# A change to a kernel

A Trainium2 kernel in Tile. Each change is traced through the code before it is run; then its result is given, and at the end why.

## The inputs

From the reference program:

~~~python
D_MODEL = 1024
BATCH = 1
SEQ = 2048
DEPTH = 1
CONV_WIDTH = D_MODEL // 2
CONV_K = 3
RWKV_WIDTH = D_MODEL - CONV_WIDTH
HEAD_SIZE = 64
RWKV_HEADS = RWKV_WIDTH // HEAD_SIZE
D_DECAY_LORA = 64
D_AAA_LORA = 64
D_GATE_LORA = 128
D_FF = -(-8 * D_MODEL // (3 * 256)) * 256
N_MOD = 6
DEEPNORM_ALPHA = (2.0 * DEPTH) ** 0.25
DEEPNORM_BETA = (8.0 * DEPTH) ** -0.25
LN_EPS = 1e-5
GN_EPS = 64e-5
N_CONV_COLS = 3 * CONV_WIDTH
N_SHIFT_COLS = 3 * RWKV_WIDTH + D_DECAY_LORA + D_AAA_LORA + D_GATE_LORA
N_IN_COLS = N_CONV_COLS + N_SHIFT_COLS
kernel_name = "hymba_conv_rwkv7_deepnorm_adaln"
_drawn_inputs = setup_inputs
def setup_inputs(seed: int = 0) -> dict:
    key = jax.random.key(seed)
    ks = jax.random.split(key, 24)
    def nrm(k, shape, scale):
        return jax.random.normal(k, shape, jnp.float32) * scale
    L, D = DEPTH, D_MODEL
    return {
        "x": nrm(ks[0], (BATCH, SEQ, D), 1.0),
        "c": nrm(ks[1], (BATCH, D), 1.0),
        "w_mod": nrm(ks[2], (L, D, N_MOD * D), 0.1 * D ** -0.5),
        "b_mod": nrm(ks[3], (L, N_MOD * D), 0.02),
        "w_in": nrm(ks[4], (L, D, N_IN_COLS), D ** -0.5),
        "conv_w": nrm(ks[5], (L, CONV_K, CONV_WIDTH), CONV_K ** -0.5),
        "mu_shift": jax.random.uniform(ks[6], (L, N_SHIFT_COLS), jnp.float32),
        "w0": jax.random.uniform(ks[7], (L, RWKV_WIDTH), jnp.float32, -5.0, -1.0),
        "w_decay_up": nrm(ks[8], (L, D_DECAY_LORA, RWKV_WIDTH), 0.1 * D_DECAY_LORA ** -0.5),
        "a0": nrm(ks[9], (L, RWKV_WIDTH), 0.1),
        "a_up": nrm(ks[10], (L, D_AAA_LORA, RWKV_WIDTH), 0.1 * D_AAA_LORA ** -0.5),
        "g_up": nrm(ks[11], (L, D_GATE_LORA, RWKV_WIDTH), D_GATE_LORA ** -0.5),
        "k_k": 0.85 + nrm(ks[12], (L, RWKV_WIDTH), 0.02),
        "k_a": 1.0 + nrm(ks[13], (L, RWKV_WIDTH), 0.02),
        "r_k": nrm(ks[14], (L, RWKV_HEADS, HEAD_SIZE), 0.1),
        "lnx_g": 1.0 + nrm(ks[15], (L, RWKV_WIDTH), 0.02),
        "lnx_b": nrm(ks[16], (L, RWKV_WIDTH), 0.02),
        "w_out": nrm(ks[17], (L, D, D), DEEPNORM_BETA * D ** -0.5),
        "ln1_g": 1.0 + nrm(ks[18], (L, D), 0.02),
        "ln1_b": nrm(ks[19], (L, D), 0.02),
        "w_ffn_in": nrm(ks[20], (L, D, 2 * D_FF), D ** -0.5),
        "w_ffn_out": nrm(ks[21], (L, D_FF, D), DEEPNORM_BETA * D_FF ** -0.5),
        "ln2_g": 1.0 + nrm(ks[22], (L, D), 0.02),
        "ln2_b": nrm(ks[23], (L, D), 0.02),
    }
def setup_inputs(seed=0):
    import zlib
    import numpy as np
    out = dict(_drawn_inputs(seed))
    spreads = {}
    factors = {'w_decay_up': 8.0,
     'a0': 7.069,
     'a_up': 7.212,
     'k_k': 32.986,
     'k_a': 8.0,
     'lnx_g': 23.344,
     'lnx_b': 24.348,
     'ln1_g': 2.793,
     'ln1_b': 2.72,
     'ln2_g': 7.95,
     'ln2_b': 8.219}
    for name, (base, spread) in spreads.items():
        noise = np.random.default_rng([zlib.crc32(name.encode()), seed]).standard_normal(out[name].shape)
        drawn = base * np.exp(spread * noise) if base else spread * noise
        out[name] = __import__('jax').numpy.asarray(drawn.astype(out[name].dtype))
    for name, factor in factors.items():
        out[name] = (out[name] * factor).astype(out[name].dtype)
    return out
~~~

## The kernel

This version passes the check below. Parts that the changes do not touch are left out, as marked.

~~~python
import collections
import functools
import itertools
import math
from contextlib import ExitStack
import concourse.bass as bass
import concourse.tile as tile
from concourse import mybir
from concourse._compat import with_exitstack
F32 = mybir.dt.float32
F32R = mybir.dt.float32r
AF = mybir.ActivationFunctionType
ALU = mybir.AluOpType
AX = mybir.AxisListType
PSUM = bass.MemoryType.PSUM
DRAM = bass.MemoryType.DRAM
P = 128
D = 1024
KT = D // P
S = 2048
DFF = 2816
FT = DFF // P
FK = FT // 2
FFS = [k + h * FK for k in range(FK) for h in range(2)]
NQ = 4
QT = S // NQ
C = 64
NC_Q = QT // C
NHP = 4
HB = 16
HT = 1024
FB = 2
MMB, RBB = 3, 2
ORDER = (
# ... lines 35 to 39 left out
FIRST = 8
AHEAD = 3
MOD_AT = {(0, 3): (2,), (1, 0): (3,), (1, 1): (4,), (1, 2): (5,)}
D_SS, D_B, D_SC, D_PQ, D_U, D_S, D_X, D_PT, D_G = 3.5, 6.0, 4.0, 34.0, 1.7, 1.85, 1.2, 12.0, 2.5
MM = 0.216
ALPHA = 2.0 ** 0.25
LN_EPS = 1e-5
GN_EPS = 64e-5
KAPPA = 0.5 * math.exp(-0.5)
V_W0, V_A0, V_KK, V_KA, V_RK, V_LG, V_LB = 0, 4, 8, 12, 16, 20, 24
V_MU = 28
V_CW = 42
V_LN1G, V_LN1B = 54, 62
V_BMOD = 70
NV = 118
K_ID, K_BLK, K_MASK, K_RST = 0, 128, 256, 512
NK = 1024
class Interleave:
    def __init__(self):
        self.now, self.tasks = 0.0, []
    def spawn(self, task):
        self.tasks.append([self.now, None, task])
    def side(self):
        for t in self.tasks:
            if t[0] <= self.now and (t[1] is None or t[1]()):
                try:
                    cost, wait, *cond = next(t[2])
                except StopIteration:
                    self.tasks.remove(t)
                    return True
                self.now += cost
                t[0], t[1] = self.now + wait, cond[0] if cond else None
                return True
        return False
    def __call__(self, stream):
        more = True
        while more or self.tasks:
            if self.side():
                continue
            cost = next(stream, 0) if more else None
            if cost == 0:
                more = False
            elif cost is not None:
                self.now += cost
            elif self.tasks and not self.side():
                self.now = min(t[0] for t in self.tasks if t[0] > self.now)
@with_exitstack
def kernel_body(
    ctx: ExitStack,
    tc: tile.TileContext,
    xT: bass.AP,
# ... lines 91 to 100 left out
    wfo: bass.AP,
    rows: bass.AP,
    cst: bass.AP,
    ginit: bass.AP,
    out: bass.AP,
    dbg=None,
):
    nc = tc.nc
    act, dve, pool, pe = nc.scalar, nc.vector, nc.gpsimd, nc.tensor
    load = nc.sync.dma_start
    const = ctx.enter_context(tc.tile_pool(name="const", bufs=1))
    dram = ctx.enter_context(tc.tile_pool(name="dram", bufs=1, space=DRAM))
    psum = ctx.enter_context(tc.tile_pool(name="psum", bufs=1, space=PSUM))
    yT = dram.tile([KT, P, S], F32, name="yT")
    h2d = dram.tile([KT, P, S], F32, name="h2d")
    xhd = dram.tile([S, D], F32, name="xhd")
    gtd = dram.tile([D], F32, name="gtd")
    fd = dram.tile([S // HT, 7, FK, P, 512], F32, name="fd")
    vecs = const.tile([P, NV], F32, name="vecs")
    load(out=vecs, in_=vec)
    cs = const.tile([P, KT], F32, name="cs")
    load(out=cs, in_=cT)
    kst = const.tile([P, NK], F32, name="kst")
# ... lines 124 to 127 left out
    ones = const.tile([P, P], F32, name="ones")
    dve.memset(ones, 1.0)
    nhalf = const.tile([P, 16], F32, name="nhalf")
    dve.memset(nhalf, -0.5)
    pmod = const.tile([P, 40], F32, name="pmod")
    sh1, sc1p, gt1p, sh2, sc2 = (pmod[:, 8 * i:8 * i + 8] for i in range(5))
    s_c = const.tile([P, KT], F32, name="s_c")
    th_c = const.tile([P, KT], F32, name="th_c")
# ... lines 136 to 138 left out
    def mm_tile(name):
        return psum.tile([P, 512], F32, tag="mm", name=name, bufs=MMB)
    def mod_sum(j, acc):
        for kt in range(KT):
            for n in range(2):
                ns = slice(n * 512, (n + 1) * 512)
                w = lnp.tile([P, 512], F32, tag="xr", name=f"wm{j}_{kt}_{n}", bufs=2)
                load(out=w, in_=wmod2[j - 2, kt, :, ns])
                if kt == 0:
                    dve.tensor_scalar(acc[:, ns], w, s_c[:, 0:1], None, ALU.mult)
                else:
                    dve.scalar_tensor_tensor(out=acc[:, ns], in0=w, scalar=s_c[:, kt:kt + 1], in1=acc[:, ns],
                                             op0=ALU.mult, op1=ALU.add)
    def mod_cols(j, acc):
        ps = mm_tile(f"psm{j}")
        for n in range(KT):
            pe.matmul(ps[:, n:n + 1], acc[:, n * P:(n + 1) * P], ones[:, 0:1], start=True, stop=True)
        dve.tensor_tensor(out=pmod[:, j * 8:j * 8 + 8], in0=ps[:, :KT],
                          in1=vecs[:, V_BMOD + j * 8:V_BMOD + j * 8 + 8], op=ALU.add)
    def mod_row(acc, bpool):
        for n in range(2):
            ns = slice(n * 512, (n + 1) * 512)
            ps = mm_tile(f"psm5_{n}")
            pe.matmul(ps, ones, acc[:, ns], start=True, stop=True)
            br = bpool.tile([1, 512], F32, tag="cg", name=f"br{n}", bufs=1)
            load(out=br, in_=rows[4, ns].unsqueeze(0))
            dve.scalar_tensor_tensor(out=br, in0=ps[0:1, :], scalar=1.0, in1=br, op0=ALU.add, op1=ALU.add)
            load(out=gtd[ns].unsqueeze(0), in_=br)
    def split(hi, lo, raw, lo_eng=None):
        act.copy(out=hi, in_=raw)
        (lo_eng or pool).tensor_sub(lo, raw, hi)
    def mm3(ps, lh, ll, rh, rl, start, stop):
        pe.matmul(ps, lh, rh, start=start, stop=False)
        pe.matmul(ps, lh, rl, start=False, stop=False)
        pe.matmul(ps, ll, rh, start=False, stop=stop)
    wp = ctx.enter_context(tc.tile_pool(name="wp", bufs=1))
    hp_ = ctx.enter_context(tc.tile_pool(name="hp", bufs=1))
    lnp = ctx.enter_context(tc.tile_pool(name="lnp", bufs=1))
    s2 = const.tile([P, 8], F32, name="s2")
    b2 = const.tile([P, 8], F32, name="b2")
    def f512(tag, name, bufs, dt=F32):
        return wp.tile([P, 512], dt, tag=tag, name=name, bufs=bufs)
    def half_weight(src, name):
        raw = f512("raw", "r" + name, 3)
        load(out=raw, in_=src)
        wh = f512("wh", "h" + name, 4, F32R)
        wl = f512("wl", "l" + name, 4, F32R)
        split(wh, wl, raw)
        return wh, wl
    def dense(mov, *tiles):
        pss = [mm_tile("d" + name) for _, name in tiles]
        for h in range(2):
            ws = [half_weight(w[:, 4 * h:4 * h + 4, :].rearrange("p k c -> p (k c)"), f"{name}_{h}")
                  for w, name in tiles]
            for k in range(4):
                kk, ks = 4 * h + k, slice(k * P, (k + 1) * P)
                for ps, (wh, wl) in zip(pss, ws):
                    for i, (l, r) in enumerate(((wh, mov[kk][0]), (wh, mov[kk][1]), (wl, mov[kk][0]))):
                        pe.matmul(ps, l[:, ks], r, start=kk == 0 and i == 0, stop=kk == KT - 1 and i == 2)
                        yield MM
        return pss
    def hpair(name):
        return [hp_.tile([P, QT], F32R, tag="hT", name=name + x, bufs=HB) for x in "hl"]
    def temp(name):
        return hp_.tile([P, 512], F32, tag="hT", name=name, bufs=HB)
    def norm_stats(z, u):
        st = lnp.tile([P, 2, 6], F32, tag="st", name="st" + u, bufs=2)
        for n in range(2):
            dve.bn_stats(out=st[:, n, :], in_=z[:, n * 512:(n + 1) * 512])
        return norm_scale(st, u)
    def norm_scale(st, u):
        mv = lnp.tile([P, 2], F32, tag="mv", name="mv" + u, bufs=2)
        dve.bn_aggr(out=mv, in_=st)
        rs = lnp.tile([P, 2], F32, tag="rs", name="rs" + u, bufs=2)
        pool.tensor_scalar(rs[:, 0:1], mv[:, 1:2], LN_EPS, None, ALU.add)
        pool.tensor_tensor(out=rs[:, 0:1], in0=rs[:, 0:1], in1=nhalf[:, 0:1], op=ALU.pow)
        dve.scalar_tensor_tensor(out=rs[:, 1:2], in0=mv[:, 0:1], scalar=-1.0, in1=rs[:, 0:1],
                                 op0=ALU.mult, op1=ALU.mult)
        return rs
    def out_proj(q, spawn):
        qs = slice(q * QT, (q + 1) * QT)
        ys = []
        for k in range(KT):
            raw = lnp.tile([P, QT], F32, tag="xr", name=f"yr{q}_{k}", bufs=2)
            load(out=raw, in_=yT[k, :, qs])
            hi, lo = hpair(f"y{q}_{k}")
            split(hi, lo, raw, dve)
            ys.append((hi, lo))
        xz = lnp.tile([P, 4, D], F32, tag="xz", name=f"xz{q}", bufs=1)
        load(out=xz, in_=x[qs, :].rearrange("(a p) d -> p a d", p=P))
        def add(n, mt):
            yield 0, 1.2
            pst = psum.tile([P, 4, P], F32, tag="rb", bufs=RBB, name=f"mtt{q}_{n}")
            for a in range(4):
                pe.transpose(pst[:, a, :], mt[:, a * P:(a + 1) * P], ident)
            xs = xz[:, :, n * P:(n + 1) * P]
            dve.scalar_tensor_tensor(out=xs, in0=xs, scalar=ALPHA, in1=pst, op0=ALU.mult, op1=ALU.add)
            yield 0.45, 0
        def norm():
            yield 0, 3.0
            for a in range(4):
                z = xz[:, a, :]
                rs = norm_stats(z, f"a{q}_{a}")
                act.activation(z, z, AF.Identity, scale=rs[:, 0:1], bias=rs[:, 1:2])
                t0 = q * QT + a * P
                load(out=xhd[t0:t0 + P, :], in_=z)
                hb = lnp.tile([P, KT, P], F32, tag="hb", name=f"hb{q}_{a}", bufs=1)
                yield 0, 5.0 if a else 7.0
                for n in range(2):
                    ps = psum.tile([P, 4, P], F32, tag="rb", bufs=RBB, name=f"ht{q}_{a}_{n}")
                    for i in range(4):
                        k = 4 * n + i
                        pe.transpose(ps[:, i, :], z[:, k * P:(k + 1) * P], ident)
                    for i in range(4):
                        k = 4 * n + i
                        act.activation(hb[:, k, :], ps[:, i, :], AF.Identity, scale=s2[:, k:k + 1],
                                       bias=b2[:, k:k + 1])
                    yield 0.45, 1.0
                load(out=h2d[:, :, t0:t0 + P].rearrange("k p t -> p k t"), in_=hb)
        for ns in ((0, 1), (2,), (3,), (4,), (5,), (6, 7)):
            pss = yield from dense(ys, *((wout[n], f"o{q}_{n}") for n in ns))
            for n, ps in zip(ns, pss):
                mt = lnp.tile([P, QT], F32, tag="mt", name=f"mt{q}_{n}", bufs=1)
                act.activation(mt, ps, AF.Identity, scale=gt1p[:, n:n + 1])
                spawn(add(n, mt))
        spawn(norm())
    with ExitStack() as ph1:
        rw = ph1.enter_context(tc.tile_pool(name="rw", bufs=1))
        dsc = ph1.enter_context(tc.tile_pool(name="dsc", bufs=1, space=DRAM))
        def first_mods():
            macc = lnp.tile([P, 4, D], F32, tag="xz", name="macc0", bufs=1)
            slots = (("ST", 2, rw), ("ST", 2, rw), ("Ns", 1, rw), ("BK", 1, rw), ("VS", 2, rw), ("VS", 2, rw),
                     ("hb", 1, lnp))
            def loads():
                for i in range(2 * KT):
                    if i < 3:
                        w = macc[:, 1 + i, :]
                    else:
                        tag, bufs, pool_ = slots[(i - 3) % len(slots)]
                        w = pool_.tile([P, KT * P], F32, tag=tag, name=f"wm0_{i}", bufs=bufs)
                    load(out=w, in_=wmod1[1 - i % 2, i // 2])
                    yield w
            left = loads()
            ws = [next(left) for _ in range(4)]
            yield
            for n in range(KT):
                ws += itertools.islice(left, max(0, FIRST - len(ws)))
                ps = mm_tile(f"psm0_{n}")
                acc = macc[:, 0, n * P:(n + 1) * P]
                for j in (1, 0):
                    w = ws.pop(0)
                    acc = macc[:, 0, n * P:(n + 1) * P] if j else rw.tile([P, P], F32, tag="Xs", name=f"acc{n}", bufs=2)
                    for kt in range(KT):
# ... lines 292 to 294 left out
                        elif kt == 0:
                            dve.tensor_scalar(acc, wk, sk, None, ALU.mult)
                        else:
                            dve.scalar_tensor_tensor(out=acc, in0=wk, scalar=sk, in1=acc, op0=ALU.mult, op1=ALU.add)
                    if j or n % 2:
# ... lines 300 to 309 left out
        omu = rw.tile([P, 14], F32, name="omu")
        dve.tensor_scalar(omu, vecs[:, V_MU:V_MU + 14], -1.0, 1.0, ALU.mult, ALU.add)
        mu = vecs[:, V_MU:V_MU + 14]
        hvec = rw.tile([P, 24], F32, name="hvec")
# ... lines 314 to 321 left out
        uph = rw.tile([P, 512], F32R, name="uph")
        upl = rw.tile([P, 512], F32R, name="upl")
        gu = rw.tile([P, 512], F32, name="gu")
        carry = rw.tile([P, 14], F32, name="carry")
        dve.memset(carry, 0.0)
        zcar = rw.tile([P, 4, 2], F32, name="zcar")
        dve.memset(zcar, 0.0)
        Sst = [rw.tile([P, C], F32, name=f"Sst{i}") for i in range(NHP)]
        for i in range(NHP):
            pool.memset(Sst[i], 0.0)
        Az = rw.tile([P, NC_Q, 2, C], F32, name="Az")
        pool.memset(Az, 0.0)
        Rzs = [rw.tile([P, NC_Q, 2, C], F32, name=f"Rz{i}") for i in range(2)]
        for i in range(2):
            pool.memset(Rzs[i], 0.0)
        Gfs = [rw.tile([P, NC_Q, C], F32, name=f"Gf{i}") for i in range(2)]
        Gds = [dsc.tile([4, NC_Q, 32, 32], F32, name=f"Gd{i}") for i in range(2)]
        for i in range(2):
            pool.memset(Gfs[i], 0.0)
        def late_loads():
            load(out=kst, in_=cst)
            raw = f512("raw", "upraw", 3)
            load(out=raw, in_=wup)
            split(uph, upl, raw)
            load(out=gu, in_=gup)
            for i in range(2):
                load(out=Gds[i].rearrange("b c s t -> (b c s) t").rearrange("(p a) t -> p (a t)", p=P),
                     in_=Gfs[i][:, 0:4, :])
        def t2k(tag, name, bufs=1, dt=F32):
            return rw.tile([P, QT], dt, tag=tag, name=name, bufs=bufs)
        def shifted(ps, i, o):
            a = t2k("A", "A", 1)
            act.activation(a, ps, AF.Identity, scale=omu[:, i:i + 1])
            m = mu[:, i:i + 1]
            dve.scalar_tensor_tensor(out=o[:, 1:QT], in0=ps[:, 0:QT - 1], scalar=m, in1=a[:, 1:QT],
                                     op0=ALU.mult, op1=ALU.add)
            dve.scalar_tensor_tensor(out=o[:, 0:1], in0=carry[:, i:i + 1], scalar=m, in1=a[:, 0:1],
                                     op0=ALU.mult, op1=ALU.add)
            act.copy(out=carry[:, i:i + 1], in_=ps[:, QT - 1:QT])
        def c3(ap):
            return ap.rearrange("p (c t) -> p c t", t=C)
        def unit(n, q, hp, r, kx, vx, lo):
            u = f"{q}_{hp}"
            th, tl, sg = lo
            def until(what, i):
                return lambda: i < 0 or (what, i) in done
# ... lines 368 to 389 left out
            pss = psum.tile([P, NC_Q], F32, tag="rb", bufs=RBB, name="ss" + u)
# ... lines 391 to 394 left out
            rn2 = rw.tile([P, NC_Q], F32, tag="rn2", name="rn2" + u, bufs=3)
# ... lines 396 to 400 left out
            BK = rw.tile([P, NC_Q, 2 * C], F32, tag="BK", name="BK" + u, bufs=1)
# ... lines 402 to 417 left out
            Pc = rw.tile([P, NC_Q, C + 1], F32, tag="Pc", name="Pc" + u, bufs=2)
# ... lines 419 to 426 left out
            VS = rw.tile([P, 2, NC_Q + 1, C], F32, tag="VS", name="VS" + u, bufs=2)
            for c4 in range(NC_Q // 4):
                ps = psum.tile([P, 4, P], F32, tag="rb", bufs=RBB, name=f"pv{u}_{c4}")
# ... lines 430 to 436 left out
            def slot(h, c):
                return NC_Q if h == 0 and c == 0 else c
            ST = rw.tile([P, NC_Q, 2, 2, C], F32, tag="ST", name="ST" + u, bufs=2)
            for c2 in range(NC_Q // 2):
                ps = psum.tile([P, 2, 2, 2, C], F32, tag="rb", bufs=RBB, name=f"sc{u}_{c2}")
                for ci in range(2):
                    c = 2 * c2 + ci
                    for i, z in enumerate((Az, Rz)):
                        pe.matmul(ps[:, ci, i].rearrange("p h t -> p (h t)"), BK[:, c, :],
                                  z[:, c].rearrange("p h t -> p (h t)"), start=True, stop=True)
# ... lines 447 to 452 left out
            for c4 in range(NC_Q // 4):
                BT = rw.tile([P, 4, 2 * C], F32, tag="BT", name=f"BT{u}_{c4}", bufs=4)
                BTs.append(BT)
                ps = psum.tile([P, 4, P], F32, tag="rb", bufs=RBB, name=f"bt{u}_{c4}")
# ... lines 457 to 462 left out
            Np = rw.tile([P, NC_Q, C], F32, tag="Np", name="Np" + u, bufs=1)
# ... lines 464 to 471 left out
            Nd = dsc.tile([4, NC_Q, 32, 32], F32, tag="Nd", name="Nd" + u, bufs=2)
# ... lines 473 to 477 left out
            Ns = rw.tile([P, 1024], F32, tag="Ns", name="Ns" + u, bufs=1)
# ... lines 479 to 481 left out
            G = rw.tile([P, 384], F32, tag="G", name="G" + u, bufs=1)
# ... lines 483 to 485 left out
            prs = [rw.tile([P, 512], F32, tag="pr", name=f"pr{u}_{i}", bufs=2) for i in range(2)]
            def dots(*terms):
                vs = []
                for pr, (_, i0, i1) in zip(prs, terms):
                    shape = list(i0.shape)[1:]
                    v = pr[:, :math.prod(shape)]
                    v = v.rearrange("p (j k) -> p j k", k=shape[-1]) if len(shape) == 2 else \
                        v.rearrange("p (j t k) -> p j t k", k=shape[-1], t=shape[1])
                    dve.tensor_tensor(out=v, in0=i0, in1=i1, op=ALU.mult)
                    vs.append(v)
                for v, (o, _, _) in zip(vs, terms):
                    dve.tensor_reduce(out=o, in_=v, axis=AX.X, op=ALU.add)
# ... lines 498 to 501 left out
            T = rw.tile([P, 4, 16], F32, tag="T", name="T" + u, bufs=1)
# ... lines 503 to 512 left out
            GT = rw.tile([P, NC_Q, 32], F32, tag="G", name="GT" + u, bufs=1)
            dve.transpose(out=GT, in_=Gf[:, :, 0:32])
            yield 0, D_PQ
            Q = rw.tile([P, NC_Q, 32], F32, tag="pr", name="Q" + u, bufs=2)
            psq = psum.tile([P, NC_Q, 32], F32, tag="sv", name="pq" + u, bufs=1)
# ... lines 518 to 526 left out
            psg = psum.tile([P, NC_Q, 32], F32, tag="sv", name="pg" + u, bufs=1)
# ... lines 528 to 541 left out
            psY = psum.tile([P, NC_Q // 2, 2, C], F32, tag="y", name="y" + u, bufs=1)
            for c in range(NC_Q):
                psX = psum.tile([P, C], F32, tag="ch", name=f"x{u}_{c}", bufs=1)
                for h in range(2):
                    pe.matmul(psX[h * 64:h * 64 + 64, :], ST[:, c, 0, h, :], VS[:, h, slot(h, c), :], start=True, stop=True)
                Xs = rw.tile([P, C], F32, tag="Xs", name=f"xs{u}_{c}", bufs=2)
                dve.tensor_copy(Xs, psX)
                VU = rw.tile([P, 2, C], F32, tag="VU", name=f"VU{u}_{c}", bufs=4)
# ... lines 550 to 552 left out
                psU = psum.tile([P, C], F32, tag="ch", name=f"u{u}_{c}", bufs=1)
# ... lines 554 to 558 left out
                SP = rw.tile([P, C], F32, tag="SP", name=f"sp{u}_{c}", bufs=2)
# ... lines 560 to 563 left out
                psS = psum.tile([P, C], F32, tag="ch", name=f"s{u}_{c}", bufs=1)
# ... lines 565 to 585 left out
            ms = rw.tile([P, NC_Q], F32, tag="ms", name="ms" + u, bufs=2)
            dve.tensor_reduce(out=ms, in_=y8, axis=AX.X, op=ALU.add)
            pool.tensor_scalar(ms, ms, -1.0 / C, None, ALU.mult)
            yc = rw.tile([P, NC_Q, C], F32, tag="yc", name="yc" + u, bufs=1)
            dve.tensor_tensor(out=yc, in0=y8, in1=ms.unsqueeze(2).to_broadcast([P, NC_Q, C]), op=ALU.add)
            ysq = rw.tile([P, NC_Q, C], F32, tag="yo", name="ysq" + u, bufs=1)
            act.activation(ysq, yc, AF.Square)
            vs = rw.tile([P, NC_Q], F32, tag="vs", name="vs" + u, bufs=2)
# ... lines 594 to 598 left out
            psT = psum.tile([P, 4, P], F32, tag="sv", name="pt" + u, bufs=1)
# ... lines 600 to 606 left out
            psG = psum.tile([P, 512], F32, tag="sv", name="g" + u, bufs=1)
# ... lines 608 to 613 left out
        def conv(q, g, hT):
            psc, = yield from dense(hT, (win[4 + g], f"{q}_{4 + g}"))
            cg = t2k("cg", f"cg{q}_{g}")
            act.copy(out=cg, in_=psc)
            psu, = yield from dense(hT, (win[8 + g], f"{q}_{8 + g}"))
            z = rw.tile([P, QT + 2], F32, tag="z", name=f"z{q}_{g}", bufs=1)
            pool.tensor_copy(z[:, 0:2], zcar[:, g, :])
# ... lines 621 to 626 left out
            dve.scalar_tensor_tensor(out=t, in0=z[:, 2:QT + 2], scalar=w[2], in1=t, op0=ALU.mult, op1=ALU.add)
            psb, = yield from dense(hT, (win[g], f"{q}_{g}"))
            dve.tensor_tensor(out=t, in0=t, in1=psb, op=ALU.mult)
            load(out=yT[g, :, q * QT:(q + 1) * QT], in_=t)
        class Inputs:
            def __init__(self, q, before=None):
                self.q, self.before, self.got = q, before, []
            def __getitem__(self, k):
                while len(self.got) <= (min(k + 1, KT - 1) if self.before else k):
                    self.make(len(self.got))
                return self.got[k]
            def make(self, k):
                q = self.q
# ... lines 640 to 642 left out
                else:
                    xr = lnp.tile([P, QT], F32, tag="xr", name=f"xr{q}_{k}", bufs=2)
# ... lines 645 to 647 left out
                if self.before:
                    act.activation(xr, xr, AF.Identity, scale=sc1p[:, k:k + 1], bias=sh1[:, k:k + 1])
                    pool.tensor_sub(hl, xr, hh)
                else:
                    dve.tensor_scalar(xr, xr, sc1p[:, k:k + 1], sh1[:, k:k + 1], ALU.mult, ALU.add)
                    dve.tensor_sub(hl, xr, hh)
                self.got.append((hh, hl))
        def low_rank(q, hT):
            ps, ps2 = yield from dense(hT, (win[24], f"{q}_24"), (win[25], f"{q}_25"))
            t1 = t2k("r", f"lr{q}")
            shifted(ps, 12, t1)
# ... lines 659 to 667 left out
        def rkv(q, hp, hT, lo):
            n = NHP * q + hp
            u = f"{q}_{hp}"
            ps, = yield from dense(hT, (win[12 + hp], f"{q}_{12 + hp}"))
            r = t2k("r", "r" + u)
            shifted(ps, hp, r)
            ps, = yield from dense(hT, (win[16 + hp], f"{q}_{16 + hp}"))
            kx = t2k("k", "k" + u)
            shifted(ps, 4 + hp, kx)
            ps, = yield from dense(hT, (win[20 + hp], f"{q}_{20 + hp}"))
            vx = rw.tile([P, QT + C], F32, tag="v", name="v" + u, bufs=1)
            shifted(ps, 8 + hp, vx[:, 0:QT])
            pool.tensor_copy(vx[:, QT:QT + C], vx[:, 0:C])
            spawn(unit(n, q, hp, r, kx, vx, lo))
        def finish_mod(macc):
            for j in (2, 3, 4):
                mod_cols(j, macc[:, j - 2, :])
            mod_row(macc[:, 3, :], rw)
            dve.tensor_scalar(gt1p, gt1p, 1.0, None, ALU.add)
            dve.scalar_tensor_tensor(out=s2, in0=sc2, scalar=1.0, in1=vecs[:, V_LN1G:V_LN1G + 8],
                                     op0=ALU.add, op1=ALU.mult)
            dve.scalar_tensor_tensor(out=b2, in0=sc2, scalar=1.0, in1=vecs[:, V_LN1B:V_LN1B + 8],
                                     op0=ALU.add, op1=ALU.mult)
            dve.tensor_tensor(out=b2, in0=b2, in1=sh2, op=ALU.add)
            yield 2.5
        def stream():
            for q in range(NQ):
                hT = Inputs(q, None if q else mods)
                lo = yield from low_rank(q, hT)
                if q == 0:
                    macc = lnp.tile([P, 4, D], F32, tag="xz", name="macc1", bufs=1)
                todo = list(ORDER[q])
                while todo:
                    at = 0
                    while todo[at][0] == "u" and not ready(NHP * q + int(todo[at][1])):
                        at = next((j for j, x in enumerate(todo) if x[0] == "c"), None)
                        if at is None:
                            yield None
                            at = 0
                    kind, i = todo.pop(at)
                    i = int(i)
                    if kind == "u":
                        for j in MOD_AT.get((q, i), ()):
                            mod_sum(j, macc[:, j - 2, :])
                        yield from rkv(q, i, hT, lo)
                    elif kind == "c":
                        yield from conv(q, i, hT)
                    elif kind == "f":
                        yield from finish_mod(macc)
                    else:
                        yield from out_proj(i, spawn)
        def ready(n):
            return n == 0 or ("prep", n - 1) in done
        done = set()
        with tc.manual_schedule(engines={mybir.EngineType.PE}):
            run = Interleave()
            spawn = run.spawn
            run(stream())
    PRODS = (
        (3, ("11",), ("12", "-22")),
# ... lines 728 to 733 left out
    )
    def plus_minus(out, blocks, terms, eng=None):
        a, b = terms
        (eng or dve).tensor_tensor(out=out, in0=blocks[a], in1=blocks[b.lstrip("-")],
                                   op=ALU.subtract if b[0] == "-" else ALU.add)
    def combine(blocks, terms, hi, lo, out, lo_eng):
        if len(terms) == 1:
            t = blocks[terms[0]]
        else:
            t = out()
            plus_minus(t, blocks, terms)
        split(hi, lo, t, lo_eng)
        return hi, lo
    def gather(c, i, ps, t, u):
        def add(b, in0, in1, op=ALU.add):
            if (b, t) not in c:
                c[b, t] = temp(f"c{b}{u}")
            dve.tensor_tensor(out=c[b, t], in0=in0, in1=in1, op=op)
        if i in (3, 4):
            b = "22" if i == 3 else "21"
            c[b, t] = temp(f"c{b}{u}")
            act.copy(out=c[b, t], in_=ps)
        if i == 5:
            add("12", ps, c["22", t])
        elif i == 1:
            add("22", ps, c["22", t])
            add("11", c["22", t], c["12", t], ALU.subtract)
        elif i in (4, 7):
            add("11", ps, c["11", t])
        elif i == 2:
            add("21", ps, c["21", t])
            add("22", c["22", t], ps, ALU.subtract)
        elif i == 6:
            add("22", ps, c["22", t])
    banks = itertools.cycle((("mm", MMB), ("rb", RBB), ("ch", 1), ("mm", MMB), ("rb", RBB), ("sv", 1),
                             ("mm", MMB), ("y", 1)))
    def bank(name):
        tag, bufs = next(banks)
        return psum.tile([P, 512], F32, tag=tag, name=name, bufs=bufs)
    with ExitStack() as ph2:
        fa = ph2.enter_context(tc.tile_pool(name="fa", bufs=1, reuse_waits="tile"))
        U = {}
        def cycle(*makers):
            it = itertools.cycle(makers)
            return lambda: next(it)()
        def moving(half):
            def operand(i, k, terms, raws, n):
                hi, lo = [fa.tile([P, 512], F32R, tag=f"h2{i}", name=f"u{x}{half}_{i}_{k}", bufs=8) for x in "hl"]
                U[half, i, k] = combine(raws, terms, hi, lo, sums, (dve, pool)[n % 2])
            def fetch(t, name, k):
                kk, n = 4 * (int(name[0]) - 1) + k, int(name[1]) - 1
                t0 = half * HT + n * 512
                load(out=t, in_=h2d[kk, :, t0:t0 + 512])
                return t
            def own():
                return fa.tile([P, 512], F32, tag="us", name=f"us{half}", bufs=1)
            names = ("12", "22", "11", "21")
            hb = lnp.tile([P, 2, 512], F32, tag="hb", name=f"bh{half}", bufs=1)
            if half == 0:
                sums = cycle(lambda: hb[:, 0, :], lambda: hb[:, 1, :], own)
                for k in range(4):
                    raws = {}
                    for b in names:
                        t = (lnp.tile([P, 512], F32, tag="xr", name=f"b{k}_{b}", bufs=2) if b == "21" else
                             fa.tile([P, 512], F32, tag="rawx", name=f"b{k}_{b}", bufs=4))
                        raws[b] = fetch(t, b, k)
                    for n, (i, _, terms) in enumerate(PRODS):
                        operand(i, k, terms, raws, n + k)
                return
            xz = lnp.tile([P, 4, D], F32, tag="xz", name="bz", bufs=1)
            slots = [xz[:, i // 2, i % 2 * 512:(i % 2 + 1) * 512] for i in range(8)] + [hb[:, 0, :], hb[:, 1, :]]
            slots += [lnp.tile([P, 512], F32, tag="xr", name=f"bx{i}", bufs=2) for i in range(2)]
            slots += [temp(f"bt{i}") for i in range(4)]
            sums = cycle(lambda: temp("us"), own)
            raws = {k: {} for k in range(4)}
            for b in names:
                for k in range(4):
                    raws[k][b] = fetch(slots.pop(0), b, k)
            yield
            for i, _, terms in PRODS:
                for k in range(4):
                    operand(i, k, terms, raws[k], k)
                yield
        def weights():
            for half in range(S // HT):
                for ff in FFS:
                    u = f"{half}_{ff}"
                    raws = {}
                    for b in ("11", "12", "22", "21"):
                        raws[b] = (f512("raw", f"w{u}_{b}", 3) if b[0] == "1" else
                                   fa.tile([P, 512], F32, tag="rawx", name=f"w{u}_{b}", bufs=4))
                        h = int(b[1]) - 1
                        load(out=raws[b],
                             in_=wfi[(int(b[0]) - 1) * FT + ff][:, 4 * h:4 * h + 4, :].rearrange("p k c -> p (k c)"))
                    for i, terms, _ in PRODS:
                        yield combine(raws, terms, f512("wh", f"wh{u}_{i}", 4, F32R), f512("wl", f"wl{u}_{i}", 4, F32R),
                                      lambda: temp(f"ws{u}_{i}"), pool)
        def ffn_in():
            for _ in moving(0):
                pass
            todo = weights()
            got = list(itertools.islice(todo, AHEAD))
            for half in range(S // HT):
                F = {}
                for ff in FFS:
                    u = f"{half}_{ff}"
                    M, c = {}, {}
                    after = moving(half + 1) if ff == FFS[-1] and half + 1 < S // HT else iter(())
                    next(after, None)
                    for i, _, _ in PRODS:
                        got += itertools.islice(todo, 1)
                        wh, wl = got.pop(0)
                        M[i] = bank(f"f{u}_{i}")
                        for k in range(4):
                            ks = slice(k * P, (k + 1) * P)
                            mm3(M[i], wh[:, ks], wl[:, ks], *U[half, i, k], k == 0, k == 3)
                            yield 3 * MM
                        next(after, None)
                        gather(c, i, M[i], 0, u)
                    for n in range(HT // 512):
                        g, up = c[f"1{n + 1}", 0], c[f"2{n + 1}", 0]
                        th = temp(f"th{u}_{n}")
                        act.activation(th, g, AF.Tanh, scale=0.5)
                        dve.scalar_tensor_tensor(out=th, in0=th, scalar=1.0, in1=g, op0=ALU.add, op1=ALU.mult)
                        dve.scalar_tensor_tensor(out=th, in0=th, scalar=0.5, in1=up, op0=ALU.mult, op1=ALU.mult)
                        F[f"{n + 1}{1 + ff // FK}"] = th
                    if ff >= FK:
                        k = ff - FK
                        for i, terms, _ in PRODS:
                            if len(terms) == 1:
                                t = F[terms[0]]
                            else:
                                t = temp(f"fs{half}_{i}_{k}")
                                plus_minus(t, F, terms)
                            load(out=fd[half, i - 1, k], in_=t)
        with tc.manual_schedule(engines={mybir.EngineType.PE}):
            run = Interleave()
            def stream2():
                yield from out_proj(NQ - 1, run.spawn)
                yield from ffn_in()
            run(stream2())
    with ExitStack() as ph3:
        fo = ph3.enter_context(tc.tile_pool(name="fo", bufs=1, reuse_waits="tile"))
        rws = lnp.tile([P, 4, D], F32, tag="xz", name="rws", bufs=1)
        gt2, ag, ab, g2 = (rws[:, i, :] for i in range(4))
        b2r = lnp.tile([P, D], F32, tag="hb", name="b2r", bufs=1)
        load(out=gt2, in_=gtd.partition_broadcast(P))
        for i, t in enumerate((ag, ab, g2, b2r)):
            load(out=t, in_=rows[i].partition_broadcast(P))
        pool.tensor_scalar(rws[:, 1:3, :], rws[:, 1:3, :], ALPHA, None, ALU.mult)
        def residual(c, half, b, t):
            t0, ms = half * HT + (int(b[0]) - 1) * 512 + t * P, slice((int(b[1]) - 1) * 512, int(b[1]) * 512)
            r = lnp.tile([P, 512], F32, tag="xr", name=f"r{half}_{b}_{t}", bufs=2)
            load(out=r, in_=xhd[t0:t0 + P, ms])
            pool.tensor_tensor(out=r, in0=r, in1=ag[:, ms], op=ALU.mult)
            pool.tensor_tensor(out=r, in0=r, in1=ab[:, ms], op=ALU.add)
            dve.tensor_tensor(out=c[b, t], in0=c[b, t], in1=r, op=ALU.add)
        stats = {}
        def stat(c, half, b, t):
            if (half, b[0], t) not in stats:
                stats[half, b[0], t] = fo.tile([P, 2, 6], F32, tag="st2", name=f"st{half}_{b}_{t}", bufs=5)
            dve.bn_stats(out=stats[half, b[0], t][:, int(b[1]) - 1, :], in_=c[b, t])
        def norm(c, half, a, t):
            t0 = half * HT + (int(a) - 1) * 512 + t * P
            rs = norm_scale(stats[half, a, t], f"b{half}_{a}_{t}")
            for m in range(2):
                ms = slice(m * 512, (m + 1) * 512)
                z = c.pop((f"{a}{m + 1}", t))
                act.activation(z, z, AF.Identity, scale=rs[:, 0:1], bias=rs[:, 1:2])
                dve.tensor_tensor(out=z, in0=z, in1=g2[:, ms], op=ALU.mult)
                (dve if m and half == S // HT - 1 else pool).tensor_tensor(out=z, in0=z, in1=b2r[:, ms], op=ALU.add)
                load(out=out[0, t0:t0 + P, ms], in_=z)
        W = {}
        def weight(b, k):
            if (b, k) not in W:
                ms = slice((int(b[1]) - 1) * 512, int(b[1]) * 512)
                w = W[b, k] = fo.tile([P, 512], F32, tag="w", name=f"w{b}_{k}", bufs=4 * FK)
                load(out=w, in_=wfo[FK * (int(b[0]) - 1) + k, :, ms])
                (pool if b in ("12", "21") else dve).tensor_tensor(out=w, in0=w, in1=gt2[:, ms], op=ALU.mult)
            return W[b, k]
        steps = [(half, p, k) for half in range(S // HT) for p in range(7) for k in range(FK)]
        def f_loads():
            for half, p, k in steps:
                i = PRODS[p][0]
                f = fo.tile([P, 512], F32, tag="fr", name=f"fr{half}_{i}_{k}", bufs=6)
                load(out=f, in_=fd[half, i - 1, k])
                yield f
        def w_loads():
            for _, p, k in steps:
                names = [b.lstrip("-") for b in PRODS[p][2]]
                yield {b: weight(b, k) for b in names}
        def operands():
            fs, ws, blocks = f_loads(), w_loads(), []
            got = list(itertools.islice(fs, 3))
            for half, p, k in steps:
                got += itertools.islice(fs, 1)
                f = got.pop(0)
                i, _, terms = PRODS[p]
                u = f"{half}_{i}_{k}"
                fh = fo.tile([P, 512], F32R, tag="fh", name="fh" + u, bufs=4)
                fl = fo.tile([P, 512], F32R, tag="fl", name="fl" + u, bufs=4)
                split(fh, fl, f, dve)
                t = fo.tile([P, 512], F32, tag="ws", name="ws" + u, bufs=2) if len(terms) == 2 else None
                blocks += itertools.islice(ws, 4 - len(blocks))
                yield fh, fl, *combine(blocks.pop(0), terms, f512("wh", "oh" + u, 4, F32R),
                                       f512("wl", "ol" + u, 4, F32R), lambda: t, pool)
        todo = operands()
        got = list(itertools.islice(todo, AHEAD))
        c, M, later = ({}, {}), {}, collections.deque()
        for n, (half, p, k) in enumerate(steps):
            got += itertools.islice(todo, 1)
            fh, fl, wh, wl = got.pop(0)
            i = PRODS[p][0]
            if k == 0:
                M[i] = [psum.tile([P, 512], F32, tag=tag, name=f"o{half}_{i}_{t}", bufs=bufs) for t, (tag, bufs) in
                        enumerate(((("mm", MMB),) * 3 + (("ch", 1),), (("rb", RBB),) * 2 + (("sv", 1), ("y", 1)))[p % 2])]
            for t in range(4):
                ts = slice(t * P, (t + 1) * P)
                mm3(M[i][t], fh[:, ts], fl[:, ts], wh, wl, k == 0, k == FK - 1)
            if later and n % 2:
                for f in later.popleft():
                    f()
            if k < FK - 1:
                continue
            for t in range(4):
# ... lines 959 to 971 left out
def _arrays(inp):
    import numpy as np
    def c(a):
        return np.ascontiguousarray(a)
# ... lines 976 to 999 left out
    return dict(
# ... lines 1001 to 1011 left out
        wfo=c(inp["w_ffn_out"][0].reshape(FT, P, D)),
        rows=c(np.stack([inp["ln1_g"][0], inp["ln1_b"][0], inp["ln2_g"][0], inp["ln2_b"][0], b_mod[5]])),
        cst=cst,
        ginit=ginit,
    )
_OUTS = [((1, S, D), "float32")]
def kernel(**inputs):
    import numpy as _np
    import concourse.bacc as _bacc
    import concourse.tile as _tile
    from concourse import mybir as _mybir
    from concourse.bass_utils import run_bass_kernel_spmd as _run
    nc = _bacc.Bacc("TRN2", target_bir_lowering=False, num_devices=1)
    arrays, args = {}, []
    for name, a in _arrays(inputs).items():
        arrays[f"in_{name}_dram"] = a
        args.append(nc.dram_tensor(f"in_{name}_dram", a.shape, _mybir.dt.from_np(a.dtype), kind="ExternalInput").ap())
    for i, (shape, dtype) in enumerate(_OUTS):
        dt = _mybir.dt.from_np(_np.dtype(dtype))
        args.append(nc.dram_tensor(f"out_{i}_dram", shape, dt, kind="ExternalOutput").ap())
    with _tile.TileContext(nc, schedule_with_timeline_sim=True) as tc:
        kernel_body(tc, *args)
    r = _run(nc, [arrays], core_ids=[0])
    got = tuple(r.results[0][f"out_{i}_dram"] for i in range(len(_OUTS)))
    return got[0]
~~~

## The check

Each version is built for the chip and then run in the instruction-level simulator with its race detector on. The run must end, and the outputs must be finite and agree with the reference within bounds. A version can fail by a data race, a semaphore race, a deadlock, NaN or inf, wrong values, a read of memory that it has not written, or a refusal by the build. The simulator fills memory that was never written with NaN and refuses most reads of bytes that still belong to an earlier tile. Tile gives a tile its slot at its first write; tiles of one tag take their slots in the order in which the code first writes them, while other ready work may be reordered; a deadlock over slots is found when the kernel is built.

## Change 1, to the kernel above

~~~diff
--- before.py
+++ after.py
@@ -202,7 +202,7 @@
     def temp(name):
         return hp_.tile([P, 512], F32, tag="hT", name=name, bufs=HB)
     def norm_stats(z, u):
-        st = lnp.tile([P, 2, 6], F32, tag="st", name="st" + u, bufs=2)
+        st = lnp.tile([P, 2, 6], F32, tag="st", name="st" + u, bufs=5)
         for n in range(2):
             dve.bn_stats(out=st[:, n, :], in_=z[:, n * 512:(n + 1) * 512])
         return norm_scale(st, u)
@@ -850,6 +850,10 @@
                             yield 3 * MM
                         next(after, None)
                         gather(c, i, M[i], 0, u)
+                    if half and ff == FFS[2]:
+                        late_rows()
+                    if half and ff == FFS[-1]:
+                        got3.extend(itertools.islice(todo3, AHEAD))
                     for n in range(HT // 512):
                         g, up = c[f"1{n + 1}", 0], c[f"2{n + 1}", 0]
                         th = temp(f"th{u}_{n}")
@@ -866,32 +870,26 @@
                                 t = temp(f"fs{half}_{i}_{k}")
                                 plus_minus(t, F, terms)
                             load(out=fd[half, i - 1, k], in_=t)
-        with tc.manual_schedule(engines={mybir.EngineType.PE}):
-            run = Interleave()
-            def stream2():
-                yield from out_proj(NQ - 1, run.spawn)
-                yield from ffn_in()
-            run(stream2())
-    with ExitStack() as ph3:
-        fo = ph3.enter_context(tc.tile_pool(name="fo", bufs=1, reuse_waits="tile"))
-        rws = lnp.tile([P, 4, D], F32, tag="xz", name="rws", bufs=1)
-        gt2, ag, ab, g2 = (rws[:, i, :] for i in range(4))
-        b2r = lnp.tile([P, D], F32, tag="hb", name="b2r", bufs=1)
-        load(out=gt2, in_=gtd.partition_broadcast(P))
-        for i, t in enumerate((ag, ab, g2, b2r)):
-            load(out=t, in_=rows[i].partition_broadcast(P))
-        pool.tensor_scalar(rws[:, 1:3, :], rws[:, 1:3, :], ALPHA, None, ALU.mult)
+        rw3 = []
+        def late_rows():
+            rws = lnp.tile([P, 4, D], F32, tag="xz", name="rws", bufs=1)
+            b2r = lnp.tile([P, D], F32, tag="hb", name="b2r", bufs=1)
+            rw3.extend([rws[:, i, :] for i in range(4)] + [b2r])
+            load(out=rws[:, 0, :], in_=gtd.partition_broadcast(P))
+            for i in range(4):
+                load(out=rw3[1 + i], in_=rows[i].partition_broadcast(P))
+            pool.tensor_scalar(rws[:, 1:3, :], rws[:, 1:3, :], ALPHA, None, ALU.mult)
         def residual(c, half, b, t):
             t0, ms = half * HT + (int(b[0]) - 1) * 512 + t * P, slice((int(b[1]) - 1) * 512, int(b[1]) * 512)
             r = lnp.tile([P, 512], F32, tag="xr", name=f"r{half}_{b}_{t}", bufs=2)
             load(out=r, in_=xhd[t0:t0 + P, ms])
-            pool.tensor_tensor(out=r, in0=r, in1=ag[:, ms], op=ALU.mult)
-            pool.tensor_tensor(out=r, in0=r, in1=ab[:, ms], op=ALU.add)
+            pool.tensor_tensor(out=r, in0=r, in1=rw3[1][:, ms], op=ALU.mult)
+            pool.tensor_tensor(out=r, in0=r, in1=rw3[2][:, ms], op=ALU.add)
             dve.tensor_tensor(out=c[b, t], in0=c[b, t], in1=r, op=ALU.add)
         stats = {}
         def stat(c, half, b, t):
             if (half, b[0], t) not in stats:
-                stats[half, b[0], t] = fo.tile([P, 2, 6], F32, tag="st2", name=f"st{half}_{b}_{t}", bufs=5)
+                stats[half, b[0], t] = lnp.tile([P, 2, 6], F32, tag="st", name=f"st{half}_{b}_{t}", bufs=5)
             dve.bn_stats(out=stats[half, b[0], t][:, int(b[1]) - 1, :], in_=c[b, t])
         def norm(c, half, a, t):
             t0 = half * HT + (int(a) - 1) * 512 + t * P
@@ -900,22 +898,23 @@
                 ms = slice(m * 512, (m + 1) * 512)
                 z = c.pop((f"{a}{m + 1}", t))
                 act.activation(z, z, AF.Identity, scale=rs[:, 0:1], bias=rs[:, 1:2])
-                dve.tensor_tensor(out=z, in0=z, in1=g2[:, ms], op=ALU.mult)
-                (dve if m and half == S // HT - 1 else pool).tensor_tensor(out=z, in0=z, in1=b2r[:, ms], op=ALU.add)
+                dve.tensor_tensor(out=z, in0=z, in1=rw3[3][:, ms], op=ALU.mult)
+                (dve if m and half == S // HT - 1 else pool).tensor_tensor(out=z, in0=z, in1=rw3[4][:, ms], op=ALU.add)
                 load(out=out[0, t0:t0 + P, ms], in_=z)
         W = {}
         def weight(b, k):
             if (b, k) not in W:
                 ms = slice((int(b[1]) - 1) * 512, int(b[1]) * 512)
-                w = W[b, k] = fo.tile([P, 512], F32, tag="w", name=f"w{b}_{k}", bufs=4 * FK)
+                tag = "h2" + "147265"[len(W) // 8]
+                w = W[b, k] = fa.tile([P, 512], F32, tag=tag, name=f"w{b}_{k}", bufs=8)
                 load(out=w, in_=wfo[FK * (int(b[0]) - 1) + k, :, ms])
-                (pool if b in ("12", "21") else dve).tensor_tensor(out=w, in0=w, in1=gt2[:, ms], op=ALU.mult)
+                (pool if b in ("12", "21") else dve).tensor_tensor(out=w, in0=w, in1=rw3[0][:, ms], op=ALU.mult)
             return W[b, k]
         steps = [(half, p, k) for half in range(S // HT) for p in range(7) for k in range(FK)]
         def f_loads():
             for half, p, k in steps:
                 i = PRODS[p][0]
-                f = fo.tile([P, 512], F32, tag="fr", name=f"fr{half}_{i}_{k}", bufs=6)
+                f = fa.tile([P, 512], F32, tag="rawx", name=f"fr{half}_{i}_{k}", bufs=4)
                 load(out=f, in_=fd[half, i - 1, k])
                 yield f
         def w_loads():
@@ -924,25 +923,33 @@
                 yield {b: weight(b, k) for b in names}
         def operands():
             fs, ws, blocks = f_loads(), w_loads(), []
-            got = list(itertools.islice(fs, 3))
+            got = list(itertools.islice(fs, 2))
             for half, p, k in steps:
                 got += itertools.islice(fs, 1)
                 f = got.pop(0)
                 i, _, terms = PRODS[p]
                 u = f"{half}_{i}_{k}"
-                fh = fo.tile([P, 512], F32R, tag="fh", name="fh" + u, bufs=4)
-                fl = fo.tile([P, 512], F32R, tag="fl", name="fl" + u, bufs=4)
+                fh = fa.tile([P, 512], F32R, tag="h23", name="fh" + u, bufs=8)
+                fl = fa.tile([P, 512], F32R, tag="h23", name="fl" + u, bufs=8)
                 split(fh, fl, f, dve)
-                t = fo.tile([P, 512], F32, tag="ws", name="ws" + u, bufs=2) if len(terms) == 2 else None
+                t = None
+                if len(terms) == 2:
+                    t = (lnp.tile([P, 512], F32, tag="mt", name="ws" + u, bufs=1) if k % 2 else
+                         fa.tile([P, 512], F32, tag="us", name="ws" + u, bufs=1))
                 blocks += itertools.islice(ws, 4 - len(blocks))
                 yield fh, fl, *combine(blocks.pop(0), terms, f512("wh", "oh" + u, 4, F32R),
                                        f512("wl", "ol" + u, 4, F32R), lambda: t, pool)
-        todo = operands()
-        got = list(itertools.islice(todo, AHEAD))
+        with tc.manual_schedule(engines={mybir.EngineType.PE}):
+            run = Interleave()
+            todo3, got3 = operands(), []
+            def stream2():
+                yield from out_proj(NQ - 1, run.spawn)
+                yield from ffn_in()
+            run(stream2())
         c, M, later = ({}, {}), {}, collections.deque()
         for n, (half, p, k) in enumerate(steps):
-            got += itertools.islice(todo, 1)
-            fh, fl, wh, wl = got.pop(0)
+            got3 += itertools.islice(todo3, 1)
+            fh, fl, wh, wl = got3.pop(0)
             i = PRODS[p][0]
             if k == 0:
                 M[i] = [psum.tile([P, 512], F32, tag=tag, name=f"o{half}_{i}_{t}", bufs=bufs) for t, (tag, bufs) in
~~~

### Trace

1. Hunks, in order.
 - `norm_stats`: tag `st` in `lnp` goes from 2 to 5 slots.
 - `ffn_in`: in half 1, `late_rows()` runs after the products of `FFS[2]`. `got3.extend(itertools.islice(todo3, AHEAD))` runs after the products of `FFS[-1]`.
 - The old phase 2 run block, pool `fo` and the row loads are removed. `late_rows` makes `rws` (tag `xz`) and `b2r` (tag `hb`), reached through list `rw3`.
 - `residual`, `norm` and `weight` index `rw3`. `stat` takes tag `st` from `lnp`.
 - `weight` takes tags `h21, h24, h27, h22, h26, h25` of `fa`, 8 slots each.
 - `f_loads` takes `rawx` (4 slots). `fh`/`fl` share `h23` (8 slots). `ws` alternates `mt` and `us`. The prefetch falls from 3 to 2.
 - The run block moves below `operands`. The final loop uses `got3`/`todo3`, inside `ph2`.

2. Python names. Is everything bound when `ffn_in` runs? `late_rows`, `operands`, `W`, `steps` and `stats` are defined above `run(stream2())`, and `todo3, got3 = operands(), []` precedes it too. `ffn_in` only calls `got3.extend`, so it keeps the outer list; its own `todo`, `got`, `c` and `M` are local. The `norm` inside `out_proj` is local and shadows the later one. The printed lines bind every name that the change adds or moves. Lines 959 to 971 are left out and not guessed at.

3. Row values. `rw3` is `[rws0, rws1, rws2, rws3, b2r]`. `gtd` goes to 0, and `load(out=rw3[1 + i], in_=rows[i]...)` puts rows 0..3 in 1..4: ln1_g, ln1_b, ln2_g, ln2_b. ALPHA multiplies `rws[:, 1:3, :]`, which is entries 1 and 2. The readers take 1 and 2 in `residual`, 3 and 4 in `norm`, 0 in `weight`, which matches the old `ag, ab, g2, b2r, gt2`. `gtd` is written by `mod_row` in phase 1. The first read of entry 0 is in `weight`, reached at ff = 21 of half 1, while `late_rows` ran at ff = 1 of half 1, so the bytes have a writer first.

4. Is `xz` still wanted when `rws` takes its only slot? The last holder is `bz` of `moving(1)`. That generator has one yield after the fetches and seven more, one per product. At ff = 21 of half 0 it gets one `next(after, None)` before the loop and seven inside, eight in all, so every `operand` reading `raws` is emitted before half 1 begins. `bh1` in `hb` ends likewise. The side task `norm()` of q = 3 uses `xz3` and `hb3_a`. `xz3` is written before `bz`, and its waits add up to tens of microseconds, against hundreds of yields of `3 * MM` in half 0. Half 1 needs that task's `h2d` anyway. Both single slots are therefore free without a cycle.

5. The `h2*` tags. In half 1, `U[1, i, k]` fills each tag: 2 tiles by 4 k = 8. Their last readers are the matmuls of ff = 21. The `extend` sits after the whole `for i, _, _ in PRODS` loop, so all those matmuls already stand in PE's program order. A first write of `w12_0` waits for matmuls that wait on nothing newer. No U is read afterwards: half 1 has no further `ff`.

6. W slot count. `W` holds 4 blocks by `FK` = 11, that is 44 tiles. `len(W) // 8` is taken before insertion: tile 0 gives 0 (`h21`), tile 8 gives 1 (`h24`), tile 40 to 43 gives 5 (`h25`, 4 of 8 slots). No tag gets a ninth permanent tile, and none is `h23`. A tile that lives to the end never blocks another.

7. `h23`. Each step takes 2 tiles. The extend makes steps 0..2, 6 tiles. Loop trip 0 makes step 3 (8 tiles) and consumes 0. Trip 1 makes step 4, whose slots come from step 0, and its `mm3` calls were emitted in trip 0. In a middle trip n, step n+3 needs step n-1, already emitted. On the last three trips `islice` gives nothing. Four pairs fit exactly, and `wh`/`wl` with 4 slots each follow the same count.

8. `rawx`. `weights()` yields 2*22*7 = 308 entries, and `got` starts 3 ahead, so the last combine is emitted before the extend. `operands` keeps 2 prefetched plus the current one, 3 of 4 slots. `f` is read by `split(fh, fl, f, dve)` in its own step. The fourth slot is slack, and step 0 reads nothing a later load must free.

9. Could an early `fd` read meet an unwritten block? The extend creates steps 0, 1, 2 and fetches `f` for 0..4, all half 0, p = 0. Their stores were issued in half 0 with ff from 11 up: `load(out=fd[half, i - 1, k], in_=t)`. The last stores of half 1 (k = 10) follow the extend in code, while half 1 steps begin at step 77, created in trip 74. Tile carries the DRAM tile dependency; the Trainium skill ("DMA: Bandwidth & Descriptors") says a dependent DMA must wait for the first one's completion semaphore, not rely on its queue. Those reads follow their stores.

10. `ws` tiles. `k % 2` gives `mt`, otherwise `us`; k = 10 and the next k = 0 both ask for `us`, one slot. The earlier holder is read by `act.copy` and `pool.tensor_sub` in the same `combine`, before the next `plus_minus`. That costs a wait only. Shapes agree: `mt` is [P, QT] with QT = 512. The last `mt` of `out_proj` is released by its `add` transposes, long before.

11. `st`. Shape [P, 2, 6] is the same for both users. Phase 3 had 5 slots under `st2` and has 5 under `st`; the q = 3 statistics are read by `bn_aggr` at once, so nothing long-lived is added. `stat` in `dve.bn_stats` fills index 0 and 1 as before.

12. Engine legality. Weights are fp32 SBUF tiles multiplied on Pool or Vector with SBUF operands. `combine` writes F32R `hi` and `lo`, as before, and no GpSimd operand is PSUM. The PSUM tags and their order are unchanged: `bank` for M in ffn_in, then `mm/ch` and `rb/sv/y`.

13. Space. `fa` keeps 7*8*2 KiB + 8 + 2 = 122 KiB, and `fo` is gone. The new bytes are three `st` slots, 48 B each or at most 128 B padded, under 0.4 KiB. They also stand in phase 1 beside `rw`, whose total cannot be formed because several of its tiles are on omitted lines.

14. Removed waits. Closing `fa` before opening `fo` made phase 3 tiles wait for phase 2 ones; now the same-tag slot releases do that, tile by tile. PE's manual block still ends before the final loop. The operands emitted inside it hold no PE instruction, so the PE sequence is the same as before.

15. Weighing. No fault follows from the printed lines. The riskiest new access is the write of `w12_0` and `fh` into slots of `U` during ff = 21. It is closed by the extend standing after the product loop, with at most 8 tiles per tag. What remains is a thin chance of lost SBUF room in phase 1. The forecast is a pass.

Verdict before the run: it passes the check (chance of passing: 85 in 100).

### Result

The version passed the check.

## Why change 1 passed

A near version deadlocked:

~~~text
DeadlockException: Deadlock detected!
Tile r0_11_1_23762 (needed by I-23763, InstDMACopy from kernel.py::885) is waiting for a slot of tag 'xr' of pool 'lnp' (bufs=2); all of that tag's slots are held by r0_11_0_23698, r0_12_0_23703.
Tile w11_10_23473 (needed by I-23474, InstDMACopy from kernel.py::910) is waiting for a slot of tag 'h22' of pool 'fa' (bufs=8); all of that tag's slots are held by w11_2_23246, w11_3_23272, w11_4_23299, w11_5_23326, w11_6_23361, w11_7_23392, w11_8_23419, w11_9_23446.
[cut]
~~~

From that version to this one:

~~~diff
--- before.py
+++ after.py
@@ -906,5 +906,5 @@
             if (b, k) not in W:
                 ms = slice((int(b[1]) - 1) * 512, int(b[1]) * 512)
-                tag = "h2" + "1472265"[len(W) // 8]
+                tag = "h2" + "147265"[len(W) // 8]
                 w = W[b, k] = fa.tile([P, 512], F32, tag=tag, name=f"w{b}_{k}", bufs=8)
                 load(out=w, in_=wfo[FK * (int(b[0]) - 1) + k, :, ms])
~~~

The easiest place to break is the placement of the 44 resident weight tiles. `W` keeps each for reuse in both halves, so its slot stays taken once written. With `"147265"[len(W) // 8]`, tags h21, h24, h27, h22 and h26 each get 8 tiles and h25 gets 4, against `bufs=8`. h23 is left to `fh`/`fl`, where four pairs fill the 8 slots.

The near version has `"1472265"`, so indexes 24 to 31 and 32 to 39 both map to h22. The first 22 tiles are w12 and w22, which makes w11_2 index 24 and w11_10 index 32. The message shows exactly that: w11_10 waits for h22, all eight slots held by w11_2 to w11_9. Those tiles are needed again in half 1, beyond the blocked load, so no slot frees. The `xr` wait of r0_11_1 is likely a consequence, but the message is cut and does not show it.

The rule, from the code and the message: a tag may not hold more permanent tiles than `bufs`. The earlier occupants, the `U` tiles, have their last readers emitted before `got3.extend`, which stands after the product loop of `FFS[-1]`.

The trace in hindsight. The forecast was right, and step 6 decided it: 8 tiles in each of five tags, 4 in h25, none in h23, no ninth permanent tile. Its closing words are false: "A tile that lives to the end never blocks another". Such a tile blocks every further request once the tag is full, as w11_2 to w11_9 block w11_10 in h22. The count before it is correct, so the conclusion stands. Steps 5 and 7 recount correctly: 2 by 4 = 8 `U` tiles per tag, and four live `fh`/`fl` pairs in 8 slots. Step 13 rested on left-out lines for the phase 1 total; the passing build settles that the space suffices. It also settles the slot cycle doubts of steps 4, 8 and 10 for the build. Behaviour on the chip was not run.

To carry over. When long-lived tiles are spread over existing tags by an index string, map every index to its tag and check that no tag receives more permanent tiles than its `bufs`. Check also that the former occupants' last readers are emitted before the first new write, or wait on nothing newer.
